# A change to a kernel

A Trainium2 kernel in Tile for eight cores. Each change is traced through the code before it is run; then its result is given, and at the end why.

## The inputs

From the reference program:

~~~python
D_MODEL = 1024
BATCH = 1
SEQ = 1024
DEPTH = 1
MIX_WIDTH = D_MODEL
GDN_WIDTH = MIX_WIDTH // 2
GDN_HEAD_DIM = 64
GDN_HEADS = GDN_WIDTH // GDN_HEAD_DIM
GDN_CHUNK = 64
CONV_K = 5
SGU_WIDTH = MIX_WIDTH - GDN_WIDTH
SGU_GROUPS = 4
SGU_GROUP_DIM = SGU_WIDTH // SGU_GROUPS
SGU_CHUNK = 128
FF_DIM = 4 * D_MODEL
EPS = 1e-6
SPLIT_SIZES = (GDN_WIDTH, GDN_WIDTH, GDN_WIDTH, GDN_WIDTH,
               GDN_HEADS, GDN_HEADS, GDN_HEADS, GDN_HEADS,
               SGU_WIDTH, SGU_WIDTH)
SPLIT_POINTS = tuple(int(s) for s in np.cumsum(SPLIT_SIZES)[:-1])
IN_COLS = sum(SPLIT_SIZES)
kernel_name = "hybrid_gdn_sgu_encoder_block"
_first_inputs = setup_float32
_narrow_inputs = setup_float32
~~~

The reference program's inputs, by name, type and shape, before any split over the cores:

~~~text
x: bfloat16 [1, 1024, 1024]
norm_mix: bfloat16 [1, 1024]
w_in: bfloat16 [1, 1024, 3104]
conv_w: bfloat16 [1, 5, 1536]
a_log_fwd: bfloat16 [1, 8]
dt_bias_fwd: bfloat16 [1, 8]
a_log_bwd: bfloat16 [1, 8]
dt_bias_bwd: bfloat16 [1, 8]
gdn_norm: bfloat16 [1, 64]
sgu_v_norm: bfloat16 [1, 4, 128]
sgu_w: bfloat16 [1, 4, 128, 128]
sgu_b: bfloat16 [1, 4, 128]
sgu_out_norm: bfloat16 [1, 4, 128]
w_out: bfloat16 [1, 1024, 1024]
norm_ffn: bfloat16 [1, 1024]
w_ff1: bfloat16 [1, 1024, 4096]
w_ff2: bfloat16 [1, 4096, 1024]
norm_final: bfloat16 [1024]
~~~

## The kernel

This version passes the check below.

~~~python
from contextlib import ExitStack
import numpy as np
import ml_dtypes
from concourse import bass, mybir
AF = mybir.ActivationFunctionType
ALU = mybir.AluOpType
AX = mybir.AxisListType
BF = mybir.dt.bfloat16
F32 = mybir.dt.float32
EPS = 1e-6
LEVELS = (1, 2, 4, 8, 16, 32)
def input_shard_spec():
    head = (None, ("core_a", "core_b", "hbm"))
    return {
        "a_log_fwd": head,
        "a_log_bwd": head,
        "dt_bias_fwd": head,
        "dt_bias_bwd": head,
    }
def _consts():
    i = np.arange(128)
    same = (i[:, None] // 64) == (i[None, :] // 64)
    gt = i[:, None] > i[None, :]
    lt = i[:, None] < i[None, :]
    eq = i[:, None] == i[None, :]
    pm = (i % 64)[:, None]
    c = np.arange(64)[None, :]
    parts = {
        "ls0": same & gt,
        "ls1": same & lt,
        "ui0": same & (lt | eq),
        "ui1": same & (gt | eq),
        "ones_bd": same,
        "uc0": pm <= c,
        "uc1": pm >= c,
        "mb0": np.where(c >= pm, 0.0, -1000.0),
        "mb1": np.where(c <= pm, 0.0, -1000.0),
        "i64": pm == c,
        "fold32": i[:, None] % 32 == i[None, :] % 32,
    }
    for d in range(2):
        parts["nt%d" % d] = -1.0 * ((pm // 2 == c // 2) & (c % 2 == 1 - d) & (pm % 2 == d))
    for b in LEVELS[1:]:
        for d in range(2):
            cc = np.array([x for x in range(64) if (x // b) % 2 == d])[None, :]
            parts["nm%d_%d" % (b, d)] = -1.0 * ((pm // (2 * b) == cc // (2 * b)) & ((pm // b) % 2 == 1 - d))
    off, cols, at = {}, [], 0
    for k, v in parts.items():
        v = np.asarray(v, dtype=np.float32)
        off[k] = (at, v.shape[1])
        cols.append(v)
        at += v.shape[1]
    early = [eq, i[:, None] == (i[None, :] + 64) % 128, (i[:, None] // 64) == np.arange(2)[None, :]]
    early = np.concatenate([np.asarray(v, dtype=np.float32) for v in early], axis=1)
    return np.concatenate(cols, axis=1).astype(ml_dtypes.bfloat16), off, early.astype(ml_dtypes.bfloat16)
def kernel(tc, ins, outs):
    nc = tc.nc
    carr, coff, iarr = _consts()
    cdram = nc.inline_tensor(carr, name="kconsts")
    idram = nc.inline_tensor(iarr, name="kident")
    x = ins["x"][0]
    w_in = ins["w_in"][0].rearrange("(k p) c -> p k c", p=128)
    ET = mybir.EngineType
    with ExitStack() as es:
        pool = es.enter_context(tc.sbuf_pool(name="sb", bufs=1))
        pp = es.enter_context(tc.psum_pool(name="ps", bufs=8))
        rpool = es.enter_context(tc.sbuf_pool(name="rot", bufs=2))
        wpool = es.enter_context(tc.sbuf_pool(name="wpool", bufs=11))
        es.enter_context(tc.manual_schedule(engines={ET.PE, ET.Activation, ET.DVE, ET.SP}))
        OFF = {"ot0": "ts0", "ot1": "ts1", "ot2": "xs1", "ot3": "xs0", "f64": "E4_0", "f32": "E4_1", "hrb": "E2_0", "y1": "E2_1", "osq": "th0", "sj": "rb", "svr": "th1", "svg": "dr1", "WQ": "cdiag", "QQ": "xdiag", "PT": "wgs", "mixT": "th2", "vnr": "dr0", "gn": "xs0", "gated": "junk", "gsq": "th1", "gated2": "xs1", "junk2": "junk", "hT": "act", "ffT": "u1", "wg": "u1", "xp": "u2", "x2": "u2", "x2b": "tok", "x2l": "xoT", "junk3": "sq", "rh": "xsum", "uw": "uw2"}
        def S(name, shape, dt=BF):
            return pool.tile(shape, dt, name=name, tag=OFF.get(name, name))
        def R(name, shape, dt=BF):
            return rpool.tile(shape, dt, name=name, tag={"rl": "xsq", "rh": "xsum", "MT": "xsq"}.get(name, name))
        def PS(shape, dt=F32, name="ps"):
            return pp.tile(shape, dt, name=name, tag="ps")
        def W(name, shape):
            return wpool.tile(shape, BF, name=name, tag="w")
        V, A, G, T = nc.vector, nc.scalar, nc.gpsimd, nc.tensor
        mm = T.matmul
        wg = S("wg", [128, 8, 256])
        wgate_all = S("wgate_all", [128, 8, 32])
        xT_ = [W("xT%d" % h, [128, 4, 1024]) for h in range(2)]
        def xT(k):
            return xT_[k // 4][:, k % 4, :]
        cst = S("cst", [128, carr.shape[1]])
        ident_t = S("ident", [128, 258])
        ident, swap, oneblk = ident_t[:, 0:128], ident_t[:, 128:256], ident_t[:, 256:258]
        nmr = S("nmr", [8, 128])
        rows = S("rows", [16, 128])
        cwr = S("cwr", [5, 3, 64])
        par = S("par", [128, 4])
        gdn_bc = S("gdn_bc", [128, 64])
        vg_bc = S("vg_bc", [128, 512])
        on_bc = S("on_bc", [128, 512])
        nfin = S("nfin", [128, 256])
        xo = S("xo", [128, 1024])
        sgw = S("sgw", [128, 4, 128])
        w_sv = W("w_sv", [128, 8, 512])
        w_su = W("w_su", [128, 8, 512])
        w_out = [W("wout%d" % h, [128, 4, 1024]) for h in range(2)]
        w1 = [W("w1_%d" % f, [128, 8, 512]) for f in range(8)]
        def C(key):
            a, n = coff[key]
            return cst[:, a:a + n]
        i64 = C("i64")
        for k in range(8):
            nc.sync.dma_start_transpose(out=xT(k), in_=x[:, k * 128:(k + 1) * 128])
        pid_a = nc.scalar.partition_id()
        pid_g = nc.gpsimd.partition_id()
        w_head = w_in[:, :, 0:2048].rearrange("p k (j c) -> p k j c", j=4)[:, :, :, bass.ds(pid_a * 64, 64)]
        for k in range(8):
            nc.scalar.dma_start(out=wg[:, k, :].rearrange("p (j c) -> p j c", j=4), in_=w_head[:, k])
            if k == 0:
                nc.scalar.dma_start(out=nmr[:], in_=ins["norm_mix"][0].rearrange("(k p) -> k p", p=128))
                nc.scalar.dma_start(out=ident_t[:], in_=idram[:, :])
        A.preload_act_table_set("natural_log_exp_and_others")
        zz = S("zz", [128, 512])
        mhalf = S("mhalf", [128, 16], F32)
        G.memset(mhalf[:, 0:8], -0.5)
        G.memset(mhalf[:, 8:16], 0.5)
        V.memset(zz[:], 0.0)
        cw = ins["conv_w"][0]
        G.dma_start(out=cwr[:], in_=cw.rearrange("t (j c) -> t j c", j=3)[:, :, bass.ds(pid_g * 64, 64)])
        G.dma_start(out=wgate_all[:], in_=w_in[:, :, 2048:2080])
        for j, nm in enumerate(("a_log_fwd", "a_log_bwd", "dt_bias_fwd", "dt_bias_bwd")):
            G.dma_start(out=par[:, j:j + 1], in_=ins[nm][0:1, 0:1].to_broadcast([128, 1]))
        pid_s = nc.sync.partition_id()
        nc.sync.dma_start(out=cst[:], in_=cdram[:, :])
        nc.sync.dma_start(out=w_sv[:], in_=w_in[:, :, 2592:3104])
        nc.sync.dma_start(out=w_su[:], in_=w_in[:, :, 2080:2592])
        nc.sync.dma_start(out=xo[:], in_=x[bass.ds(pid_s * 128, 128), :])
        nc.sync.dma_start(out=rows[0:8, :], in_=ins["norm_ffn"][0].rearrange("(k p) -> k p", p=128))
        nc.sync.dma_start(out=rows[8:12, :], in_=ins["sgu_out_norm"][0])
        nc.sync.dma_start(out=rows[12:16, :], in_=ins["sgu_b"][0])
        nc.sync.dma_start(out=sgw[:], in_=ins["sgu_w"][0].rearrange("g t s -> t g s"))
        nc.sync.dma_start(out=gdn_bc[:], in_=ins["gdn_norm"][0:1, :].to_broadcast([128, 64]))
        nc.sync.dma_start(out=vg_bc[:], in_=ins["sgu_v_norm"][0:1].rearrange("a g c -> a (g c)").to_broadcast([128, 512]))
        nc.sync.dma_start(out=on_bc[:], in_=ins["sgu_out_norm"][0:1].rearrange("a g c -> a (g c)").to_broadcast([128, 512]))
        for h in range(2):
            nc.sync.dma_start(out=w_out[h][:], in_=ins["w_out"][0].rearrange("(k p) c -> p k c", p=128)[:, 4 * h:4 * h + 4, :])
        for f in range(8):
            nc.sync.dma_start(out=w1[f][:], in_=ins["w_ff1"][0].rearrange("(k p) c -> p k c", p=128)[:, :, f * 512:(f + 1) * 512])
            if f == 3:
                for n in range(4):
                    nc.sync.dma_start(out=nfin[n * 32:n * 32 + 32, :], in_=ins["norm_final"][n * 256:n * 256 + 256].unsqueeze(0).to_broadcast([32, 256]))
        def bc8(ap, n=64):
            return ap.unsqueeze(1).to_broadcast([128, 8, n])
        def sc64(ap):
            return ap.unsqueeze(2).to_broadcast([128, 8, 64])
        epsb = S("epsb", [128, 1], F32)
        ones1 = S("ones1", [128, 1])
        onesm = S("onesm", [128, 128])
        V.memset(epsb[:], EPS)
        V.memset(ones1[:], 1.0)
        V.memset(onesm[:], 1.0)
        def warm(ps, n):
            for _ in range(n):
                mm(ps[:], lhsT=zz[:, 0:128], rhs=zz[:], start=True, stop=True)
        wps = PS([128, 512], name="warm")
        warm(wps, 6)
        nps = PS([128, 8], name="nps")
        nT = S("nT", [128, 8], F32)
        mm(nps[:], lhsT=nmr[:], rhs=ident[0:8, 0:8], start=True, stop=True)
        V.tensor_copy(nT[:], nps[:])
        warm(wps, 1)
        wgs = S("wgs", [128, 8, 256])
        wgate = S("wgate", [128, 8, 4])
        wgate2 = S("wgate2", [128, 8, 4])
        sgn = S("sgn", [128, 4])
        G.tensor_copy(wgate[:], wgate_all[:].rearrange("p k (g h) -> p k g h", h=8)[:, :, :, bass.ds(pid_g, 1)].rearrange("p k g h -> p k (g h)"))
        V.memset(sgn[:, 0:2], -1.0)
        V.memset(sgn[:, 2:4], 1.0)
        Q_, K_, V_, Z_ = range(4)
        ss_b = PS([128, 8], name="ss")
        gt_b = PS([128, 8, 4], name="gt")
        pj = [PS([128, 512], name="pj%d" % j) for j in range(4)]
        rT = S("rT", [128, 16], F32)
        cwT = S("cwT", [128, 3, 5], F32)
        cdiag = S("cdiag", [128, 3, 5, 128])
        xdiag = S("xdiag", [128, 3, 5, 128])
        xoT = S("xoT", [128, 8, 128])
        swT = S("swT", [128, 4, 128])
        xr = S("xr", [128, 1], F32)
        ea = S("ea", [128, 2], F32)
        junk = S("junk", [128, 1024])
        mm(ss_b[:], lhsT=zz[:, 0:128], rhs=zz[:, 0:8], start=True, stop=False)
        mm(gt_b[:].rearrange("p a b -> p (a b)"), lhsT=zz[:, 0:128], rhs=zz[:, 0:32], start=True, stop=False)
        def gates(k):
            for t in range(8):
                mm(gt_b[:, t, :], lhsT=xT(k)[:, t * 128:(t + 1) * 128], rhs=wgate2[:, k, :], start=False, stop=False, skip_group_check=True)
        def scale_w(k):
            V.tensor_scalar(wgs[:, k, :], wg[:, k, :], nT[:, k:k + 1], None, op0=ALU.mult)
        def sumsq_x(xsum):
            for t in range(8):
                mm(ss_b[:, t:t + 1], lhsT=xsum[:, t * 128:(t + 1) * 128], rhs=ones1[:], start=False, stop=False, skip_group_check=True)
        scale_w(0)
        cps = PS([128, 3, 5], name="cps")
        for k in range(8):
            xsq = R("xsq", [128, 1024])
            V.tensor_mul(xsq[:], xT(k), xT(k))
            if k < 7:
                scale_w(k + 1)
            if k % 4:
                xs = R("xsum", [128, 1024])
                V.tensor_add(xs[:], xsum[:], xsq[:])
                xsum = xs
            else:
                xsum = xsq
            if k == 3:
                xsum0 = xsum
                V.tensor_scalar(cwT[:], cps[:], 0.5, None, op0=ALU.mult)
                V.tensor_mul(wgate2[:], wgate[:], sgn[:].unsqueeze(1).to_broadcast([128, 8, 4]))
                V.tensor_mul(wgate2[:], wgate2[:], nT[:].unsqueeze(2).to_broadcast([128, 8, 4]))
            for j in (K_, V_, Q_, Z_):
                for h in range(2):
                    mm(pj[j][h * 64:h * 64 + 64, :], lhsT=wgs[:, k, j * 64:(j + 1) * 64], rhs=xT(k)[:, h * 512:(h + 1) * 512], start=(k == 0), stop=(k == 7))
            if k == 2:
                for j in range(3):
                    for h in (0, 64):
                        mm(cps[h:h + 64, j, :], lhsT=cwr[:, j, :], rhs=ident[0:5, 0:5], start=True, stop=True)
            if k == 4:
                sumsq_x(xsum0)
            if k == 7:
                sumsq_x(xsum)
                mm(ss_b[:], lhsT=zz[:, 0:128], rhs=zz[:, 0:8], start=False, stop=True)
            for kk in {4: (0, 1, 2), 5: (3, 4), 6: (5,), 7: (6, 7)}.get(k, ()):
                gates(kk)
        def scaled(eng, out, in_, f):
            if eng is A:
                A.mul(out, in_, f)
            else:
                eng.tensor_scalar(out, in_, f, None, op0=ALU.mult)
        def tap_mats(eng, j):
            for t in range(5):
                scaled(eng, cdiag[:, j, t, :], ident, cwT[:, j, t:t + 1])
            for t, lo in ((4, 0), (3, 0), (0, 64), (1, 64)):
                scaled(eng, xdiag[:, j, t, lo:lo + 64], swap[:, lo:lo + 64], cwT[:, j, t:t + 1])
        tap_mats(A, K_)
        tap_mats(A, V_)
        for h in range(2):
            G.tensor_mul(xoT[:, 4 * h:4 * h + 4, :], xT_[h][:, :, bass.ds(pid_g * 128, 128)], nT[:, 4 * h:4 * h + 4].unsqueeze(2).to_broadcast([128, 4, 128]))
        mm(gt_b[:].rearrange("p a b -> p (a b)"), lhsT=zz[:, 0:128], rhs=zz[:, 0:32], start=False, stop=True)
        lnx = S("lnx", [128, 8], F32)
        rstd = S("rstd", [128, 8], F32)
        rstb = S("rstb", [128, 8])
        A.activation(ea[:], par[:, 0:2], AF.Exp)
        A.activation(lnx[:], ss_b[:], AF.Ln, bias=epsb[:], scale=1.0 / 1024)
        A.activation(rstb[:], lnx[:], AF.Exp, scale=-0.5)
        A.activation(rstd[:], lnx[:], AF.Exp, scale=-0.5)
        G.tensor_copy(xr[:], rstd[:, bass.ds(pid_g, 1)])
        svp = PS([128, 512], name="svp")
        def sv_proj(ks):
            for k in ks:
                mm(svp[:], lhsT=xoT[:, k, :], rhs=w_sv[:, k, :], start=(k == 0), stop=(k == 7))
        sv_proj(range(0, 1))
        rb = S("rb", [128, 512])
        rbp = PS([128, 512], name="rbp")
        for t in range(4):
            for h in range(2):
                mm(rbp[h * 64:h * 64 + 64, t * 128:(t + 1) * 128], lhsT=rstb[:, h * 4 + t:h * 4 + t + 1].to_broadcast([128, 64]), rhs=ident, start=True, stop=True)
        A.copy(rb[:], rbp[:])
        sv_proj(range(1, 6))
        gy = S("gy", [128, 8, 4], F32)
        ga = S("ga", [128, 8, 4], F32)
        V.tensor_mul(gy[:], gt_b[:], rstd[:].unsqueeze(2).to_broadcast([128, 8, 4]))
        V.tensor_add(gy[:, :, 2:4], gy[:, :, 2:4], par[:, 2:4].unsqueeze(1).to_broadcast([128, 8, 2]))
        A.activation(ga[:], gy[:], AF.Abs)
        A.activation(ga[:], ga[:], AF.Exp, scale=-1.0)
        A.activation(ga[:], ga[:], AF.Ln, bias=1.0)
        A.preload_act_table_set("exp_and_others")
        xp = S("xp", [128, 4, 516])
        G.memset(xp[:, :, 0:2], 0.0)
        G.memset(xp[:, :, 514:516], 0.0)
        def xpm(j, scale=rb):
            V.tensor_mul(xp[:, j, 2:514], pj[j][:], scale[:])
        xpm(K_)
        sp = S("sp", [128, 8, 4], F32)
        V.scalar_tensor_tensor(sp[:], gy[:], 0.0, ga[:], op0=ALU.max, op1=ALU.add)
        gf = S("gf", [128, 4, 8], F32)
        ghi = S("ghi", [128, 4, 8])
        glo = S("glo", [128, 4, 8])
        for d in range(2):
            V.tensor_scalar(gf[:, d, :], sp[:, :, 2 + d], ea[:, d:d + 1], -1.0, op0=ALU.mult, op1=ALU.mult)
        V.tensor_scalar(gf[:, 2:4, :], sp[:, :, 0:2].rearrange("p t d -> p d t"), -1.0, None, op0=ALU.mult)
        V.tensor_copy(ghi[:], gf[:])
        V.tensor_sub(glo[:], gf[:], ghi[:])
        dr = [S("dr%d" % d, [128, 8, 64]) for d in range(2)]
        V.tensor_mul(dr[0][:], bc8(C("uc0")), sc64(ghi[:, 0, :]))
        V.tensor_mul(dr[1][:], bc8(C("uc1")), sc64(ghi[:, 1, :]))
        tap_mats(G, Q_)
        act = S("act", [128, 4, 512])
        th = [S("th%d" % j, [128, 512 if j else 520], F32)[:, 0:512] for j in range(4)]
        cps2 = {}
        def conv(j, taps=range(5)):
            if 0 in taps:
                cps2[j] = PS([128, 512], name="cp%d" % j)
            cp = cps2[j]
            for t in taps:
                mm(cp[:], lhsT=cdiag[:, j, t, :], rhs=xp[:, j, t:t + 512], start=(t == 0), stop=(t == 4))
            if 4 in taps:
                for (t, n) in ((4, 2), (3, 1)):
                    mm(cp[0:64, 512 - n:512], lhsT=xdiag[:, j, t, 0:64], rhs=xp[:, j, 2:2 + n], start=False, stop=True, skip_group_check=True)
                for (t, n) in ((0, 2), (1, 1)):
                    mm(cp[64:128, 0:n], lhsT=xdiag[:, j, t, 64:128], rhs=xp[:, j, 514 - n:514], start=False, stop=True, skip_group_check=True)
                tanh(j, cp)
        def tanh(j, cp):
            A.activation(th[j], cp[:], AF.Tanh)
        def silu(j, cp):
            V.scalar_tensor_tensor(act[:, j, :], th[j], 1.0, cp[:], op0=ALU.add, op1=ALU.mult)
        ssn = {}
        def sumsq(j):
            ssn[j] = PS([128, 4, 2], name="ssn")
            for t in range(4):
                mm(ssn[j][:, t, :], lhsT=sq[:, j, t * 128:(t + 1) * 128], rhs=oneblk, start=True, stop=True)
        def ss8(j):
            return ssn[j][:].rearrange("p t h -> p h t")
        def v8(ap):
            return ap.rearrange("p (h t) -> p h t", h=2)
        def gram(src):
            dst = [PS([128, 4, 64], name="gram") for _ in range(2)]
            for t in range(4):
                for (h, r) in ((0, 0), (1, 64), (0, 64), (1, 0)):
                    c0 = t * 128 + r
                    mm(dst[h][r:r + 64, t, :], lhsT=act[h * 64:h * 64 + 64, K_, c0:c0 + 64], rhs=act[h * 64:h * 64 + 64, src, c0:c0 + 64], start=True, stop=True)
            return dst
        conv(K_)
        silu(K_, cps2[K_])
        sq = S("sq", [128, 2, 512])
        V.tensor_mul(sq[:, K_], act[:, K_], act[:, K_])
        xpm(V_)
        ecum = S("ecum", [128, 2, 3, 8], F32)
        gam = S("gam", [128, 2, 8, 64])
        beta = S("beta", [128, 2, 8], F32)
        dps = []
        for d in range(2):
            dp = PS([128, 8, 64], name="dp%d" % d)
            mm(dp[:], lhsT=ident, rhs=bc8(C("mb%d" % d)), start=True, stop=False)
            mm(dp[:], lhsT=ident, rhs=sc64(ghi[:, 2 + d, :]), start=False, stop=False)
            mm(dp[:], lhsT=ident, rhs=sc64(glo[:, 2 + d, :]), start=False, stop=False)
            mm(dp[:], lhsT=C("ls%d" % d), rhs=dr[d][:], start=False, stop=True)
            if d == 0:
                sv_proj(range(6, 7))
                gg = gram(K_)
                sv_proj(range(7, 8))
                sumsq(K_)
            A.activation(gam[:, d], dp[:], AF.Exp)
        cum = PS([128, 2, 3, 8], name="cum")
        for d in range(2):
            for n, key in enumerate(("ui%d" % d, "ls%d" % d, "ones_bd")):
                mm(cum[:, d, n, :], lhsT=C(key), rhs=ghi[:, d, :], start=True, stop=False)
                mm(cum[:, d, n, :], lhsT=C(key), rhs=glo[:, d, :], start=False, stop=True)
        A.activation(ecum[:], cum[:], AF.Exp)
        A.activation(beta[:], gf[:, 2:4, :], AF.Exp)
        svr = S("svr", [128, 512], F32)
        A.copy(svr[:], svp[:])
        su = S("su", [128, 4, 128])
        sv = S("sv", [128, 4, 128])
        vss = S("vss", [128, 2, 4], F32)
        vr = S("vr", [128, 2, 4], F32)
        sj = S("sj", [128, 4, 128])
        svg = S("svg", [128, 4, 128])
        vnr = S("vnr", [128, 4, 128])
        gated = S("gated", [128, 4, 128])
        def group_sq(src, n, gs=range(4)):
            for g in gs:
                A.activation(sj[:, g, :], src[:, g, :], AF.Square, scale=float(128 ** -0.5), accum_out=vss[:, n, g:g + 1])
        rk = S("rk", [128, 8], F32)
        ske = S("ske", [128, 8], F32)
        V.tensor_scalar(v8(ske[:]), ss8(K_), EPS, None, op0=ALU.add)
        V.reciprocal(rk[:], ske[:])
        kn = S("kn", [128, 8], F32)
        G1 = S("G1", [128, 8, 64])
        gnt = S("gnt", [128, 2, 8, 64])
        E1T = [S("E1T%d" % d, [128, 8, 64]) for d in range(2)]
        MT = [R("MT", [128, 8, 128]) for d in range(2)]
        for d in range(2):
            for h in range(2):
                G.memset(MT[d][h * 64:h * 64 + 64, :, 64 - h * 64:128 - h * 64], 0.0)
        V.tensor_mul(gnt[:, 0], gam[:, 0], bc8(C("nt0")))
        for h in range(2):
            V.tensor_mul(G1[:, 4 * h:4 * h + 4], gg[h][:], rk[:, 4 * h:4 * h + 4].unsqueeze(2).to_broadcast([128, 4, 64]))
        V.tensor_mul(E1T[0][:], gnt[:, 0], G1[:])
        V.tensor_mul(gnt[:, 1], gam[:, 1], bc8(C("nt1")))
        V.tensor_mul(E1T[1][:], gnt[:, 1], G1[:])
        lam = S("lam", [128, 2, 8], F32)
        def do_MT(d):
            for h in range(2):
                V.tensor_mul(MT[d][h * 64:h * 64 + 64, :, h * 64:h * 64 + 64], gam[h * 64:h * 64 + 64, d], G1[h * 64:h * 64 + 64])
        tok = S("tok", [128, 4, 8, 64])
        def totok(eng, j):
            tp = PS([128, 4, 128], BF, name="tp")
            for t in range(4):
                T.transpose(tp[:, t, :], act[:, j, t * 128:(t + 1) * 128], ident)
            src = tp[:].rearrange("p t (h c) -> p t h c", h=2)
            dst = tok[:, j].rearrange("p (h t) c -> p t h c", h=2)
            (eng.tensor_copy if eng is V else eng.copy)(dst, src)
        quads = [(p, r) for p in range(8) for r in (0, 64)]
        Xs = [S("xs%d" % d, [128, 8, 64]) for d in range(2)]
        Ts = [S("ts%d" % d, [128, 8, 64]) for d in range(2)]
        E = {}
        for d in range(2):
            G.tensor_copy(Xs[d][:], bc8(i64))
            G.tensor_copy(Ts[d][:], bc8(i64))
        for b in LEVELS[1:]:
            for d in range(2):
                E[b, d] = S("E%d_%d" % (b, d), [128, 8, 64])
                G.memset(E[b, d][:], 0.0)
        kqs = S("kqs", [128, 8, 64])
        q_tok, z_tok, k_tok, v_tok = tok[:, Q_], tok[:, Z_], tok[:, K_], tok[:, V_]
        XP = [PS([128, 8, 64], name="XP%d" % d) for d in range(2)]
        TP = [PS([128, 8, 64], name="TP%d" % d) for d in range(2)]
        for d in range(2):
            mm(XP[d][:], lhsT=ident, rhs=bc8(i64), start=True, stop=True)
            mm(TP[d][:], lhsT=ident, rhs=bc8(i64), start=True, stop=True)
        def do_silu(j):
            silu(j, cps2[j])
        def do_z1():
            A.activation(th[Z_], xp[:, Z_, 2:514], AF.Tanh, scale=0.5)
        def do_z2():
            V.scalar_tensor_tensor(act[:, Z_], th[Z_], 1.0, xp[:, Z_, 2:514], op0=ALU.add, op1=ALU.mult)
        def group_rstd(n):
            G.tensor_scalar(vr[:, n, :], vss[:, n, :], EPS, None, op0=ALU.add)
            G.tensor_tensor(vr[:, n, :], vr[:, n, :], mhalf[:, 0:4], op=ALU.pow)
        def do_svg():
            A.activation(sv[:].rearrange("p a b -> p (a b)"), svr[:], AF.Gelu, scale=xr[:])
        def do_lam():
            V.tensor_mul(lam[:], beta[:], rk[:].unsqueeze(1).to_broadcast([128, 2, 8]))
            G.tensor_mul(dl[:], ecum[:, :, 1, :], lam[:])
        def do_sv():
            group_sq(sv, 0)
            group_rstd(0)
            G.tensor_mul(svg[:].rearrange("p a b -> p (a b)"), sv[:].rearrange("p a b -> p (a b)"), vg_bc[:])
            G.tensor_mul(vnr[:], svg[:], vr[:, 0, :].unsqueeze(2).to_broadcast([128, 4, 128]))
        def do_su():
            A.activation(su[:].rearrange("p a b -> p (a b)"), sup[0][:], AF.Gelu, scale=xr[:])
        def do_swt():
            tps = PS([128, 4, 128], BF, name="tps")
            for g in range(4):
                T.transpose(tps[:, g, :], sgw[:, g, :], ident)
            V.tensor_copy(swT[:], tps[:])
        def gram_q():
            kq = gram(Q_)
            for h in range(2):
                V.tensor_mul(kqs[:, 4 * h:4 * h + 4], kq[h][:], rk[:, 4 * h:4 * h + 4].unsqueeze(2).to_broadcast([128, 4, 64]))
        vk = S("vk", [128, 8, 3, 64])
        kg, vn = [vk[:, :, 0], vk[:, :, 2]], vk[:, :, 1]
        nec = S("nec", [128, 2, 8], F32)
        dl = S("dl", [128, 2, 8], F32)
        kd = [S("kd%d" % d, [128, 8, 64]) for d in range(2)]
        dq = [S("dq%d" % d, [128, 8, 64]) for d in range(2)]
        dg = [S("dg%d" % d, [128, 8, 64]) for d in range(2)]
        atT = S("atT", [128, 2, 8, 64])
        zg = S("zg", [128, 8, 64])
        G.tensor_scalar(nec[:], ecum[:, :, 0, :], -1.0, None, op0=ALU.mult)
        G.tensor_tensor(kn[:], ske[:], mhalf[:, 8:16], op=ALU.pow)
        G.tensor_scalar(gdn_bc[:], gdn_bc[:], 4.0, None, op0=ALU.mult)
        for d in range(2):
            G.tensor_mul(dg[d][:], bc8(i64), sc64(ecum[:, d, 2, :]))
            G.tensor_mul(dq[d][:], bc8(i64), sc64(ecum[:, d, 0, :]))
        def operands1():
            for d in range(2):
                G.tensor_mul(kg[d], k_tok, sc64(nec[:, d, :]))
            for d in range(2):
                G.tensor_mul(kd[d][:], k_tok, sc64(dl[:, d, :]))
        def do_mixed():
            sup.append(PS([128, 4, 128], name="mp"))
            mp = sup[1]
            mm(mp[:], lhsT=rows[:], rhs=ident[0:16, 12:16].unsqueeze(2).to_broadcast([16, 4, 128]), start=True, stop=False)
            for g in range(4):
                mm(mp[:, g, :], lhsT=swT[:, g, :], rhs=vnr[:, g, :], start=False, stop=(g == 3))
        def do_gated(h):
            V.tensor_mul(gated[:, 2 * h:2 * h + 2], sup[1][:, 2 * h:2 * h + 2], su[:, 2 * h:2 * h + 2])
        opl = []
        def idle(n):
            if not opl:
                opl.append(PS([128, 8, 64], name="op"))
            for _ in range(n):
                mm(opl[0][:].rearrange("p a b -> p (a b)"), lhsT=zz[:, 0:128], rhs=zz[:], start=True, stop=True)
        def do_vn():
            V.tensor_mul(vn, v_tok, sc64(kn[:]))
        def operands2():
            for d in range(2):
                G.tensor_mul(atT[:, d], gam[:, d], kqs[:])
            G.tensor_mul(sq[:, Q_], act[:, Q_], act[:, Q_])
            G.tensor_mul(zg[:], z_tok, bc8(gdn_bc[:]))
        def load_gelu():
            A.preload_act_table_set("gelu_and_others")
        def half(ap, b, which):
            return ap.rearrange("p (g two b) -> p g two b", two=2, b=b)[:, :, which, :]
        def half8(ap, b, which):
            return ap.rearrange("p t (g two b) -> p (t g) two b", two=2, b=b)[:, :, which, :]
        def sgu_proj(dst, w, ks):
            for k in ks:
                mm(dst[:], lhsT=xoT[:, k, :], rhs=w[:, k, :], start=(k == 0), stop=(k == 7))
        def level1():
            b = 1
            for d in range(2):
                for (p, r) in quads:
                    mm(XP[d][r:r + 64, p, :], lhsT=E1T[d][r:r + 64, p, :], rhs=i64[r:r + 64, :], start=False, stop=True, skip_group_check=True)
                mm(TP[d][:], lhsT=ident, rhs=E1T[d][:], start=False, stop=True, skip_group_check=True)
                A.copy(half8(Xs[d][:], b, d), half8(XP[d][:], b, d))
                do_MT(d)
                if d == 0:
                    A.copy(half8(Ts[d][:], b, 1 - d), half8(TP[d][:], b, 1 - d))
                else:
                    V.tensor_copy(half8(Ts[d][:], b, 1 - d), half8(TP[d][:], b, 1 - d))
            yield
            yield
        def level(b):
            last = b == LEVELS[-1]
            mx = []
            for d in range(2):
                ps = PS([128, 8, 32], name="mx%d" % d)
                for p in range(8):
                    mm(ps[:, p, :], lhsT=MT[d][:, p, :], rhs=half(Xs[d][:, p, :], b, d), start=True, stop=True)
                mx.append(ps)
            for d in range(2):
                V.tensor_mul(E[b, d][:].rearrange("p t (g two b) -> p t g two b", two=2, b=b)[:, :, :, d, :],
                             mx[d][:].rearrange("p t (g b) -> p t g b", b=b),
                             C("nm%d_%d" % (b, d)).rearrange("p (g b) -> p g b", b=b).unsqueeze(1).to_broadcast([128, 8, 32 // b, b]))
            yield
            for d in range(2):
                if not last:
                    for (p, r) in quads:
                        mm(half(XP[d][r:r + 64, p, :], b, d), lhsT=Ts[d][r:r + 64, p, :], rhs=half(E[b, d][r:r + 64, p, :], b, d), start=False, stop=True, skip_group_check=True)
                for (p, r) in quads:
                    mm(half(TP[d][r:r + 64, p, :], b, 1 - d), lhsT=E[b, d][r:r + 64, p, :], rhs=half(Ts[d][r:r + 64, p, :], b, 1 - d), start=False, stop=True, skip_group_check=True)
                if not last:
                    A.copy(half8(Xs[d][:], b, d), half8(XP[d][:], b, d))
                if d == 0:
                    A.copy(half8(Ts[d][:], b, 1 - d), half8(TP[d][:], b, 1 - d))
                else:
                    V.tensor_copy(half8(Ts[d][:], b, 1 - d), half8(TP[d][:], b, 1 - d))
            yield
        fill = {
            1: ([lambda: conv(V_, (0,)), do_lam, lambda: totok(V, K_), load_gelu], [operands1]),
            2: ([lambda: conv(V_, (1, 2)), lambda: xpm(Z_)], [do_svg, do_z1, lambda: xpm(Q_)]),
            4: ([lambda: conv(V_, (3, 4)), do_z2], []),
            8: ([lambda: do_silu(V_), lambda: conv(Q_, (0, 1))], [do_sv]),
            16: ([lambda: totok(A, V_), do_vn, lambda: conv(Q_, (2,))], []),
            32: ([lambda: conv(Q_, (3, 4))], [lambda: do_silu(Q_), lambda: totok(A, Z_), do_swt]),
        }
        sup = []
        def su_proj(a, b):
            if a == 0:
                sup.append(PS([128, 512], name="sup"))
            sgu_proj(sup[0], w_su, range(a, b))
        for b in LEVELS:
            g = level1() if b == 1 else level(b)
            for part in range(2):
                next(g)
                for fn in fill[b][part]:
                    fn()
        uw = S("uw", [128, 2, 8, 128])
        for d in range(2):
            for hh in range(2):
                ps = PS([128, 4, 128])
                for p4 in range(4):
                    p = hh * 4 + p4
                    for r in (0, 64):
                        mm(ps[r:r + 64, p4, :], lhsT=Ts[d][r:r + 64, p, :], rhs=vk[r:r + 64, p, d:d + 2, :].rearrange("p a b -> p (a b)"), start=True, stop=True)
                if hh == 0:
                    V.tensor_copy(uw[:, d, 0:4, :], ps[:])
                else:
                    A.copy(uw[:, d, 4:8, :], ps[:])
        gram_q()
        totok(A, Q_)
        su_proj(0, 2)
        operands2()
        gn = S("gn", [128, 4, 128])
        mixT = S("mixT", [128, 8, 128])
        rps = PS([128, 16], name="rps")
        mm(rps[:], lhsT=rows[:], rhs=ident[0:16, 0:16], start=True, stop=True)
        V.tensor_copy(rT[:], rps[:])
        def U(d, p, r):
            return uw[r:r + 64, d, p, 64 - 64 * d:128 - 64 * d]
        def NW(d, p, r):
            return uw[r:r + 64, d, p, 64 * d:64 * d + 64]
        PT = S("PT", [128, 2, 8, 64])
        PN = S("PN", [128, 8, 64])
        QQ = S("QQ", [128, 2, 8, 64])
        WQ = S("WQ", [128, 2, 8, 64])
        p1 = []
        for h in range(2):
            ps, r = PS([128, 8, 64], name="p1"), h * 64
            for d in range(2):
                mm(ps[d * 64:d * 64 + 64], lhsT=i64[r:r + 64, :], rhs=dg[d][r:r + 64], start=True, stop=True)
            for p in range(8):
                for d in range(2):
                    mm(ps[d * 64:d * 64 + 64, p, :], lhsT=NW(d, p, r), rhs=kd[d][r:r + 64, p, :], start=False, stop=True, skip_group_check=True)
            if h == 0:
                V.tensor_copy(PT[:, h], ps[:])
            else:
                A.copy(PT[:, h], ps[:])
        pn = PS([128, 8, 64], name="pn")
        for d in range(2):
            r = d * 64
            mm(pn[r:r + 64], lhsT=i64[r:r + 64, :], rhs=dg[d][r:r + 64], start=True, stop=True)
        for p in range(8):
            for d in range(2):
                r = d * 64
                mm(pn[r:r + 64, p, :], lhsT=kd[d][r:r + 64, p, :], rhs=NW(d, p, r), start=False, stop=True, skip_group_check=True)
        V.tensor_copy(PN[:], pn[:])
        for h in range(2):
            ps, r = PS([128, 8, 64], name="p2"), h * 64
            for p in range(8):
                for d in range(2):
                    mm(ps[d * 64:d * 64 + 64, p, :], lhsT=kd[d][r:r + 64, p, :], rhs=U(d, p, r), start=True, stop=True)
            if h == 0:
                A.copy(QQ[:, h], ps[:])
            else:
                V.tensor_copy(QQ[:, h], ps[:])
        p3 = [PS([128, 8, 64], name="p3") for _ in range(2)]
        def wq(h):
            r = h * 64
            for p in range(8):
                for d in range(2):
                    mm(p3[h][d * 64:d * 64 + 64, p, :], lhsT=q_tok[r:r + 64, p, :], rhs=dq[d][r:r + 64, p, :], start=True, stop=False)
                for d in range(2):
                    mm(p3[h][d * 64:d * 64 + 64, p, :], lhsT=NW(d, p, r), rhs=atT[r:r + 64, d, p, :], start=False, stop=True)
            A.copy(WQ[:, h], p3[h][:])
        P2 = S("P2", [128, 8, 64])
        Q2 = S("Q2", [128, 8, 64])
        su_proj(2, 8)
        do_su()
        w2 = [W("w2_%d" % f, [128, 4, 1024]) for f in range(8)]
        def load_w2(f):
            nc.sync.dma_start(out=w2[f][:], in_=ins["w_ff2"][0].rearrange("(k p) c -> p k c", p=128)[:, 4 * f:4 * f + 4, :])
        load_w2(0)
        b1, b2 = PS([128, 8, 64], name="b1"), PS([128, 8, 64], name="b2")
        for p in range(8):
            for d in range(2):
                o, e = d * 64, 1 - d
                mm(b1[o:o + 64, p, :], lhsT=PN[o:o + 64, p, :], rhs=PT[o:o + 64, e, p, :], start=True, stop=True)
        for d in range(2):
            o, e = d * 64, 1 - d
            mm(b2[o:o + 64], lhsT=i64[o:o + 64, :], rhs=QQ[o:o + 64, e], start=True, stop=True)
        for p in range(8):
            for d in range(2):
                o, e = d * 64, 1 - d
                mm(b2[o:o + 64, p, :], lhsT=PT[o:o + 64, e, p, :], rhs=QQ[o:o + 64, d, p, :], start=False, stop=True, skip_group_check=True)
        A.copy(P2[:], b1[:])
        ST = S("ST", [128, 8, 64])
        G.memset(ST[0:64, 0, :], 0.0)
        G.memset(ST[64:128, 7, :], 0.0)
        osq = S("osq", [128, 8, 65], F32)
        ms = S("ms", [128, 8], F32)
        V.tensor_copy(ST[0:64, 1, :], b2[0:64, 0, :])
        V.tensor_copy(ST[64:128, 6, :], b2[64:128, 7, :])
        A.copy(Q2[:], b2[:])
        do_mixed()
        def scan(s):
            pf, pb = s, 7 - s
            ps = PS([128, 64], name="scan")
            mm(ps[0:64, :], lhsT=P2[0:64, pf, :], rhs=ST[0:64, pf, :], start=True, stop=True)
            mm(ps[64:128, :], lhsT=P2[64:128, pb, :], rhs=ST[64:128, pb, :], start=True, stop=True)
            V.tensor_add(ST[0:64, pf + 1, :], ps[0:64, :], Q2[0:64, pf, :])
            V.tensor_add(ST[64:128, pb - 1, :], ps[64:128, :], Q2[64:128, pb, :])
        xw = [PS([128, 512], name="xw") for _ in range(2)]
        def xw_res(n):
            mm(xw[n][:], lhsT=ident, rhs=xo[:, n * 512:(n + 1) * 512], start=True, stop=False)
        def xw_sgu(n):
            for c in range(4):
                mm(xw[n][:], lhsT=mixT[:, 4 + c, :], rhs=w_out[1][:, c, n * 512:(n + 1) * 512], start=False, stop=False)
        def o_intra(ps_):
            for p in ps_:
                for d in range(2):
                    for r in (0, 64):
                        mm(op[r:r + 64, p, :], lhsT=atT[r:r + 64, d, p, :], rhs=U(d, p, r), start=False, stop=True, skip_group_check=True)
        idle(1)
        op = opl[0]
        gsq = S("gsq", [128, 4, 128], F32)
        gated2 = S("gated2", [128, 4, 128])
        do_gated(0)
        scan(1)
        do_gated(1)
        for h in range(2):
            G.tensor_mul(gsq[:, 2 * h:2 * h + 2], gated[:, 2 * h:2 * h + 2], gated[:, 2 * h:2 * h + 2])
        wq(0)
        scan(2)
        wq(1)
        V.tensor_reduce(vss[:, 1, 0:2], gsq[:, 0:2], axis=AX.X, op=ALU.add)
        A.preload_act_table_set("natural_log_exp_and_others")
        o_intra(range(4))
        scan(3)
        V.tensor_reduce(vss[:, 1, 2:4], gsq[:, 2:4], axis=AX.X, op=ALU.add)
        G.tensor_scalar(vss[:, 1, :], vss[:, 1, :], 1.0 / 128, None, op0=ALU.mult)
        group_rstd(1)
        o_intra(range(4, 8))
        scan(4)
        V.tensor_mul(gated2[:].rearrange("p a b -> p (a b)"), gated[:].rearrange("p a b -> p (a b)"), on_bc[:])
        w2p = PS([128, 8, 64], name="w2p")
        for p in range(8):
            for d in range(2):
                o, e = d * 64, 1 - d
                mm(w2p[o:o + 64, p, :], lhsT=PN[o:o + 64, p, :], rhs=WQ[o:o + 64, e, p, :], start=True, stop=True)
        scan(5)
        for d in range(2):
            o, e = d * 64, 1 - d
            for p in range(8):
                mm(op[e * 64:e * 64 + 64, p, :], lhsT=WQ[o:o + 64, e, p, :], rhs=QQ[o:o + 64, d, p, :], start=False, stop=True, skip_group_check=True)
        A.copy(WQ[0:64, 1], w2p[0:64])
        A.copy(WQ[64:128, 0], w2p[64:128])
        scan(6)
        sumsq(Q_)
        V.tensor_scalar(osq[:, :, 64:65].rearrange("p (h t) o -> p h (t o)", h=2), ss8(Q_), EPS, 4096 * EPS, op0=ALU.add, op1=ALU.mult)
        xw_res(0)
        V.tensor_mul(gn[:], ident.unsqueeze(1).to_broadcast([128, 4, 128]), vr[:, 1, :].unsqueeze(2).to_broadcast([128, 4, 128]))
        for p in range(8):
            for h in range(2):
                mm(op[h * 64:h * 64 + 64, p, :], lhsT=WQ[:, h, p, :], rhs=ST[:, p, :], start=False, stop=True, skip_group_check=True)
        tpg = PS([128, 4, 128], name="tpg")
        for g in range(4):
            mm(tpg[:, g, :], lhsT=gated2[:, g, :], rhs=gn[:, g, :], start=True, stop=True)
        xw_res(1)
        osb = S("osb", [128, 8, 64])
        for h in range(2):
            A.activation(osq[:, 4 * h:4 * h + 4, 0:64], op[:, 4 * h:4 * h + 4, :], AF.Square)
            V.tensor_reduce(ms[:, 4 * h:4 * h + 4], osq[:, 4 * h:4 * h + 4, :], axis=AX.X, op=ALU.add)
        fl = S("fl", [128, 8])
        y1 = S("y1", [128, 8, 64])
        y = S("y", [128, 8, 64])
        A.copy(mixT[:, 4:8, :], tpg[:])
        A.activation(ms[:], ms[:], AF.Ln)
        A.activation(fl[:], ms[:], AF.Exp, scale=-0.5)
        xw_sgu(0)
        xw_sgu(1)
        V.tensor_mul(y1[:], op[:], zg[:])
        V.tensor_mul(y[:], y1[:], sc64(fl[:]))
        yt = S("yt", [128, 8, 64])
        with tc.collective(replica_groups=[list(range(8))], shared_outs=[yt[:]], sems=1) as cc:
            (recv,) = cc.sems
            inc = cc.remote_dma_broadcast_einops(yt[:], y[:], remote_sem=recv, rearrange="R p S f -> S p R f")
            cc.wait_inc(recv, inc, acquire=[yt[:]])
        tpy = PS([128, 4, 128], BF, name="tpy")
        for c in range(4):
            T.transpose(tpy[:, c, :], yt[:, 2 * c:2 * c + 2, :].rearrange("p a b -> p (a b)"), ident)
        V.tensor_copy(mixT[:, 0:4, :], tpy[:])
        for f in range(1, 8):
            G.tensor_copy(w2[f][0:1, 0, 0:1], yt[0:1, 0, 0:1])
            load_w2(f)
        x2b = S("x2b", [128, 1024])
        x2l = S("x2l", [128, 1024])
        hT = S("hT", [128, 8, 128])
        for n in range(2):
            for c in range(4):
                mm(xw[n][:], lhsT=mixT[:, c, :], rhs=w_out[0][:, c, n * 512:(n + 1) * 512], start=False, stop=(c == 3))
            A.copy(x2b[:, n * 512:(n + 1) * 512], xw[n][:])
        ff1 = [PS([128, 4, 128], name="ff1")]
        mm(ff1[0][:], lhsT=zz[:, 0:128], rhs=zz[:], start=True, stop=True)
        def h_part(t):
            tph = PS([128, 2, 128], BF, name="tph")
            for k in range(2):
                T.transpose(tph[:, k, :], x2b[:, (2 * t + k) * 128:(2 * t + k + 1) * 128], ident)
            if t != 2:
                V.tensor_mul(hT[:, 2 * t:2 * t + 2, :], tph[:], rT[:, 2 * t:2 * t + 2].unsqueeze(2).to_broadcast([128, 2, 128]))
            else:
                for k in range(2):
                    A.mul(hT[:, 2 * t + k, :], tph[:, k, :], rT[:, 2 * t + k:2 * t + k + 1])
        for half_ in range(2):
            h_part(2 * half_)
            h_part(2 * half_ + 1)
            for j in range(4):
                for k in range(4 * half_, 4 * half_ + 4):
                    mm(ff1[0][:, j, :], lhsT=w1[0][:, k, j * 128:(j + 1) * 128], rhs=hT[:, k, :], start=False, stop=True, skip_group_check=True)
        x2s = S("x2s", [128, 3], F32)
        junk2 = S("junk2", [128, 1024])
        hr = S("hr", [128, 1], F32)
        for n in range(2):
            A.activation(junk2[:, n * 512:(n + 1) * 512], xw[n][:], AF.Square, accum_out=x2s[:, n:n + 1])
            V.tensor_sub(x2l[:, n * 512:(n + 1) * 512], xw[n][:], x2b[:, n * 512:(n + 1) * 512])
        V.tensor_add(x2s[:, 2:3], x2s[:, 0:1], x2s[:, 1:2])
        A.activation(hr[:], x2s[:, 2:3], AF.Ln, scale=1.0 / 1024, bias=epsb[:])
        hrb16 = S("hrb16", [128, 2])
        hrb = S("hrb", [128, 128], F32)
        A.activation(hr[:], hr[:], AF.Exp, scale=-0.5)
        ffT = S("ffT", [128, 32, 128])
        rls = []
        def relu_sq(f4):
            rh = R("rh", [128, 4, 128])
            V.tensor_mul(rh[:], rls[f4][:], hrb[:].unsqueeze(1).to_broadcast([128, 4, 128]))
            V.tensor_mul(ffT[:, f4 * 4:f4 * 4 + 4, :], rh[:], rh[:])
        for f4 in range(8):
            ps = ff1[0] if f4 == 0 else PS([128, 4, 128], name="ff1")
            for j in range(4 if f4 else 0):
                for k in range(8):
                    mm(ps[:, j, :], lhsT=w1[f4][:, k, j * 128:(j + 1) * 128], rhs=hT[:, k, :], start=(k == 0), stop=(k == 7))
            rl = R("rl", [128, 4, 128])
            rls.append(rl)
            A.activation(rl[:], ps[:], AF.Relu)
            if f4 == 1:
                V.tensor_copy(hrb16[:, 0:1], hr[:])
                V.tensor_sub(hrb16[:, 1:2], hr[:], hrb16[:, 0:1])
                hps = PS([128, 128], name="hps")
                for n in range(2):
                    mm(hps[:], lhsT=hrb16[:, n:n + 1].to_broadcast([128, 128]), rhs=ident, start=(n == 0), stop=(n == 1))
                V.tensor_copy(hrb[:], hps[:])
                relu_sq(0)
            if f4 >= 1:
                relu_sq(f4)
        groups = ((0, 32), (32, 32), (64, 32), (96, 32))
        oall = [W("oall%d" % i, [128, 8, 512]) for i in range(2)]
        obs = [oall[i // 2][:, :, i % 2 * 256:i % 2 * 256 + 256] for i in range(4)]
        fold = S("f32", [128, 128], F32)
        G.tensor_copy(fold[:], C("fold32"))
        junk3 = S("junk3", [128, 512])
        with tc.collective(replica_groups=[list(range(8))], shared_outs=[oall[0][:], oall[1][:]], sems=4) as cc:
            parts = []
            def finish(gi):
                t0, m = groups[gi]
                nb = 128 // m
                cw_ = 1024 // nb
                ys = parts[gi]
                gs = S("gs%d" % gi, [128, 1], F32)
                fr = S("fr%d" % gi, [128, 1], F32)
                ot = S("ot%d" % gi, [128, cw_])
                A.activation(junk3[:, 0:cw_], ys[:], AF.Square, accum_out=gs[:])
                fps = PS([128, 1], name="fold")
                mm(fps[:], lhsT=fold[:], rhs=gs[:], start=True, stop=True)
                A.activation(fr[:], fps[:], AF.Ln, scale=1.0 / 1024, bias=epsb[:])
                A.activation(fr[:], fr[:], AF.Exp, scale=-0.5)
                V.scalar_tensor_tensor(ot[:], ys[:], fr[:, 0:1], nfin[:], op0=ALU.mult, op1=ALU.mult)
                inc = cc.remote_dma_broadcast_einops(obs[gi], ot[:], remote_sem=cc.sems[gi], repeat="R p f -> S p R f")
                cc.wait_inc(cc.sems[gi], inc, acquire=[obs[gi]])
                for n in range(nb):
                    nc.sync.dma_start(out=outs[0][0].rearrange("(r p) d -> p r d", p=128)[t0:t0 + m, :, n * cw_:(n + 1) * cw_], in_=obs[gi][n * m:(n + 1) * m])
            for gi, (t0, m) in enumerate(groups):
                nb = 128 // m
                cw_ = 1024 // nb
                ys = PS([128, cw_], name="ys%d" % gi)
                for si, src in enumerate((x2b, x2l)):
                    for n in range(nb):
                        mm(ys[n * m:(n + 1) * m, :], lhsT=ident[:, t0:t0 + m], rhs=src[:, n * cw_:(n + 1) * cw_], start=(si == 0), stop=False)
                for f in range(32):
                    if f == 40 // nb and gi:
                        finish(gi - 1)
                    for n in range(nb):
                        mm(ys[n * m:(n + 1) * m, :], lhsT=ffT[:, f, t0:t0 + m], rhs=w2[f // 4][:, f % 4, n * cw_:(n + 1) * cw_], start=False, stop=(f == 31))
                parts.append(ys)
            finish(3)
~~~

## The check

Each version is built for the chip and then run in the instruction-level simulator with its race detector on. The run must end, and the outputs must be finite and agree with the reference within bounds. A version can fail by a data race, a semaphore race, a deadlock, NaN or inf, wrong values, a read of memory that it has not written, or a refusal by the build. The simulator fills memory that was never written with NaN and refuses most reads of bytes that still belong to an earlier tile. Tile gives a tile its slot at its first write; tiles of one tag take their slots in the order in which the code first writes them, while other ready work may be reordered; a deadlock over slots is found when the kernel is built.

## Change 1, to the kernel above

~~~diff
--- before.py
+++ after.py
@@ -534,11 +534,11 @@
                     V.tensor_copy(half8(Ts[d][:], b, 1 - d), half8(TP[d][:], b, 1 - d))
             yield
         fill = {
-            1: ([lambda: conv(V_, (0,)), do_lam, lambda: totok(V, K_), load_gelu], [operands1]),
-            2: ([lambda: conv(V_, (1, 2)), lambda: xpm(Z_)], [do_svg, do_z1, lambda: xpm(Q_)]),
-            4: ([lambda: conv(V_, (3, 4)), do_z2], []),
-            8: ([lambda: do_silu(V_), lambda: conv(Q_, (0, 1))], [do_sv]),
-            16: ([lambda: totok(A, V_), do_vn, lambda: conv(Q_, (2,))], []),
+            1: ([lambda: totok(A, K_)], []),
+            2: ([do_lam, operands1, lambda: xpm(Z_)], [lambda: conv(V_, (0, 1, 2)), do_z1, lambda: xpm(Q_)]),
+            4: ([lambda: conv(V_, (3, 4)), do_z2], [load_gelu]),
+            8: ([lambda: do_silu(V_), lambda: conv(Q_, (0, 1))], [do_svg]),
+            16: ([lambda: totok(A, V_), do_vn, lambda: conv(Q_, (2,))], [do_sv]),
             32: ([lambda: conv(Q_, (3, 4))], [lambda: do_silu(Q_), lambda: totok(A, Z_), do_swt]),
         }
         sup = []
@@ -627,7 +627,6 @@
         w2 = [W("w2_%d" % f, [128, 4, 1024]) for f in range(8)]
         def load_w2(f):
             nc.sync.dma_start(out=w2[f][:], in_=ins["w_ff2"][0].rearrange("(k p) c -> p k c", p=128)[:, 4 * f:4 * f + 4, :])
-        load_w2(0)
         b1, b2 = PS([128, 8, 64], name="b1"), PS([128, 8, 64], name="b2")
         for p in range(8):
             for d in range(2):
@@ -726,6 +725,9 @@
         A.activation(fl[:], ms[:], AF.Exp, scale=-0.5)
         xw_sgu(0)
         xw_sgu(1)
+        ff1 = [PS([128, 4, 128], name="ff1")]
+        for _ in range(4):
+            mm(ff1[0][:].rearrange("p a b -> p (a b)"), lhsT=zz[:, 0:128], rhs=zz[:], start=True, stop=True)
         V.tensor_mul(y1[:], op[:], zg[:])
         V.tensor_mul(y[:], y1[:], sc64(fl[:]))
         yt = S("yt", [128, 8, 64])
@@ -737,7 +739,7 @@
         for c in range(4):
             T.transpose(tpy[:, c, :], yt[:, 2 * c:2 * c + 2, :].rearrange("p a b -> p (a b)"), ident)
         V.tensor_copy(mixT[:, 0:4, :], tpy[:])
-        for f in range(1, 8):
+        for f in range(8):
             G.tensor_copy(w2[f][0:1, 0, 0:1], yt[0:1, 0, 0:1])
             load_w2(f)
         x2b = S("x2b", [128, 1024])
@@ -747,8 +749,6 @@
             for c in range(4):
                 mm(xw[n][:], lhsT=mixT[:, c, :], rhs=w_out[0][:, c, n * 512:(n + 1) * 512], start=False, stop=(c == 3))
             A.copy(x2b[:, n * 512:(n + 1) * 512], xw[n][:])
-        ff1 = [PS([128, 4, 128], name="ff1")]
-        mm(ff1[0][:], lhsT=zz[:, 0:128], rhs=zz[:], start=True, stop=True)
         def h_part(t):
             tph = PS([128, 2, 128], BF, name="tph")
             for k in range(2):
~~~

### Trace

1. The hunks, in the diff's order.
 - `fill`: level 1 now runs only `totok(A, K_)`. `do_lam`, `operands1` and `xpm(Z_)` go to level 2 part 0. `conv(V_, (0, 1, 2))` goes to level 2 part 1, `load_gelu` to level 4 part 1, `do_svg` to level 8 part 1, `do_sv` to level 16 part 1. These touch PSUM tag `ps` (8 slots), `tok`, `lam`, `dl`, `vk`, `kd`, `th1` (svr), `rb` (sj), `dr0`, `dr1`.
 - `load_w2(0)` after `do_su()` is removed (SP queue, tag `w`, 11 slots).
 - `ff1[0]` is created and zeroed by four matmuls before `y1`, on tag `ps`.
 - The w2 loop becomes `range(8)`, so `w2[0]` gets the GpSimd one-element write and then its load.
 - The old `ff1` creation with its single zero matmul is removed.

2. PSUM slots through the levels. Entering level 1 the live tiles are XP0, XP1, TP0, TP1, `pj[Z_]` and `pj[Q_]`, six in all. `pj[K_]` and `pj[V_]` ended at their `xpm`, `svp` at `A.copy(svr[:], svp[:])`, `gg` at the `G1` products, `cum` at the `ecum` activation, and the K sums at `ske`.
 - Level 1: `tp` is the seventh.
 - Level 2 part 0: mx0 is the eighth if `tp` is still held, and mx1 then waits for the ACT copy of `tp`. That copy needs only the transposes, which sit earlier on PE, so there is no cycle.
 - Level 2 part 1: `xpm(Z_)` has ended `pj[Z_]` and both mx are consumed, so the conv tile makes 4 + 1 + 1 = 6. `xpm(Q_)` then drops that to five.
 - Level 4: 4 + cp2 + two mx = 7.
 - Level 8: `do_silu(V_)` ends cp2 and cp0 begins. If mx or cp2 lags, at most 4 + 1 + 2 + 1 = 8.
 - Level 16: 4 + cp0 + mx0 + mx1 + tp = 8, and it fits.
 - Level 32: cp0 with two mx gives 7; then tp and tps follow releases made by ACT and DVE instructions earlier in their order.
 The old table held cp2 through level 2 with both pj, a count of nine relieved by mx0's release. The new one is looser.

3. Is `k_tok` written before `operands1` reads it, and `dl` too? `totok(A, K_)` takes the `eng.copy` branch, a form that `totok(A, V_)` also takes; the source is a PSUM bf16 tile, which ACT may read, and the destination is SBUF. It is written in level 1 part 0. `do_lam` writes `lam` on DVE and `G.tensor_mul(dl[:], ecum[:, :, 1, :], lam[:])` on GpSimd, listed ahead of `operands1`, which reads `dl` for `kd`. `beta`, `rk` and `ecum` predate the levels. The consumers of `kg` and `kd` are the `uw` and p1 matmuls after level 32. Tile tracks these as read-after-write, so the order holds.

4. Does the split of the V convolution still form one group? `conv(V_, (0, 1, 2))` contains tap 0, so it creates `cps2[V_]` and sets `start=(t == 0)`. `conv(V_, (3, 4))` in level 4 reaches `stop` at tap 4, adds the edge terms and issues `tanh`. Level 4's own matmuls between them go to mx, XP and TP, which are other banks. `do_silu(V_)` comes in level 8, after `th[2]` is written, and `totok(A, V_)` in level 16 after it. `xp[:, V_]` was filled by `xpm(V_)` before the gram matrices. The chain is complete.

5. The sv branch comes later; can a shared tag be taken too soon? `svr` lives in `th1`; its next tenant is `gsq`, first written during the scan, well after `do_svg` in level 8. `sj` takes `rb`, whose last reader is `xpm(Q_)` in level 2, before level 16. `svg` and `vnr` take `dr1` and `dr0`, last read by the `dp` matmuls. `do_sv` reads `sv` from `do_svg`, one level earlier. `vnr` is read by `do_mixed` after `Q2`, and `sup[0]` is appended by `su_proj(0, 2)` after the loop. All writes precede their reads in ACT and DVE order, and GpSimd work is tied by dependencies.

6. Activation tables. `do_z1` and the V tanh now run before `load_gelu`; the Q tanh in level 32 still runs after it, as before. Is a wrong set possible? The Trainium skill's ScalarE page warns that a missing function yields a wrong result but states that the compiler back end places a load before every activation that needs one. No Exp or Ln lies between `load_gelu` and the later `natural_log_exp_and_others` preload. The change is one of time only.

7. Slots of tag `w`. First writes: xT0, xT1, w_sv, w_su, wout0, wout1, w1_0 to w1_7 are fourteen. After xT0, xT1, w_sv and w_su end, ten live tiles remain and one slot is free.
 - f=0: the GpSimd copy is the first write of `w2[0]` and takes that free slot. `load_w2(0)` follows it on SP as a tracked write-after-write.
 - f=1: takes wout1's slot, whose last reader `xw_sgu(1)` is already past on PE.
 - f=2: waits for wout0, read by the `xw` matmuls just below on PE, which need `mixT`, not w2.
 - f=3 to f=7: w1_0 to w1_4 release as ff1 proceeds. PE in ff1 needs no w2.
 - oall0 and oall1: 8 + 2 = 10 of 11.
 SP holds no instruction PE waits for between these loads except w2 itself. Is any w2 left unloaded? `range(8)` covers every `w2[f // 4]` for f up to 31.

8. The earlier `ff1`. At its first write `op`, `xw[0]` and `xw[1]` are live; `tpg` ends at the mixT copy, earlier on ACT. With `ff1` that is four, perhaps five; `tpy` makes one more, then each `tph` one. No instruction holds a slot for `ff1` hostage. Its view `"p a b -> p (a b)"` is [128, 512] fp32, one 2 KiB bank, with operands `zz[:, 0:128]` and `zz[:]` of 512 columns.

9. Does the bank still hold zeros with its bits set when ff1's `start=False` matmuls arrive? The fourth matmul has `start=True`, writes zero everywhere and, by the Trainium skill's PSUM page, sets the bits of its columns. Intervening PE writes (`tpy`, `xw`, `tph`) go to other live tiles, thus other banks. `zz` is never rewritten after its memset. Repeats in one bank are from a single full tile position, in queue order. The sums equal those of the single zeroing.

10. `yt[0:1, 0, 0:1]` for f=0 is read after `cc.wait_inc(recv, inc, acquire=[yt[:]])`, and one 1-element bf16 SBUF copy on GpSimd is legal. The element is overwritten by the load that follows.

11. Weighing: no fault emerged. The riskiest new access is the first write of `w2[0]` on GpSimd after the collective, closed by the free eleventh slot and by `load_w2(f)` following in the same trip. Next is PSUM pressure in level 2, closed by the count of at most eight plus release by ACT's copy. The forecast is a pass.

Verdict before the run: it passes the check (chance of passing: 90 in 100).

### Result

The version passed the check.

## Why change 1 passed

A near version read memory that it had not written, or went out of bounds:

~~~text
concourse.bass_interp.WorkerFailure: Worker process crashed during simulation: 1 (exit code 1), 2 (exit code 1), 3 (exit code 1), 4 (exit code 1), 5 (exit code 1), 6 (exit code 1), 7 (exit code 1), 8 (exit code 1)
Worker 1 raised RuntimeError: Attempt to read data for sbuf tensor dl_659 (id: 125) accessed memory that's uninitialized
(The other workers' errors are in this exception's `raised`, and on stderr.)
~~~

From that version to this one:

~~~diff
--- before.py
+++ after.py
@@ -535,6 +535,6 @@
             yield
         fill = {
-            1: ([lambda: totok(A, K_)], [operands1]),
-            2: ([do_lam, lambda: xpm(Z_)], [lambda: conv(V_, (0, 1, 2)), do_z1, lambda: xpm(Q_)]),
+            1: ([lambda: totok(A, K_)], []),
+            2: ([do_lam, operands1, lambda: xpm(Z_)], [lambda: conv(V_, (0, 1, 2)), do_z1, lambda: xpm(Q_)]),
             4: ([lambda: conv(V_, (3, 4)), do_z2], [load_gelu]),
             8: ([lambda: do_silu(V_), lambda: conv(Q_, (0, 1))], [do_svg]),
~~~

The place most easily broken is the order of `do_lam` and `operands1`. `operands1` computes `G.tensor_mul(kd[d][:], k_tok, sc64(dl[:, d, :]))`, and the only writer of `dl` is `G.tensor_mul(dl[:], ecum[:, :, 1, :], lam[:])` inside `do_lam`. The `fill` lists run in program order, level by level and part by part. Here level 2 part 0 reads `[do_lam, operands1, lambda: xpm(Z_)]`, so the write is traced first and Tile makes the read wait for it.

The near version kept `operands1` in level 1 part 1 and `do_lam` in level 2 part 0. The read was then traced before any write, and there was no earlier writer for a dependency to name. Its message fits: `sbuf tensor dl_659 (id: 125) accessed memory that's uninitialized`. The only lines that differ between the two versions are those two entries. The rule, from the page's checker description, is that a version can fail by a read of memory that it has not written.

`k_tok` is safe in both, since `totok(A, K_)` stands in level 1 part 0. The other moved work keeps its order too: `do_svg` precedes `do_sv`, tap 0 opens `cps2[V_]` before taps 3 and 4, and `load_w2(f)` for `f` from 0 follows the GpSimd write of the same tile.

The trace in hindsight. The forecast was right. Step 3 decided it: `do_lam` listed ahead of `operands1`.

Step 1, "`xpm(Z_)` go to level 2 part 0": it already stood there.

Step 2, "cp0 with two mx gives 7": level 32 skips XP, whose last reads are in level 16, so the live count is 2 TP, `cp0` and two mx, 5; 7 holds only while those reads lag.

Step 3, "the `uw` and p1 matmuls": `kd` is read by the `pn` and `p2` matmuls as well.

Step 4, "go to mx, XP and TP": only the level 4 mx matmuls lie between, because taps 3 and 4 run at the first yield.

The pass settles the doubts over slots and deadlock for the simulator; a chip was not run.

To carry over. When work is moved between entries of an ordered fill table, check for each moved function that every buffer it reads, here `dl`, is written by an entry traced earlier.
